# A change to a kernel

A Trainium2 kernel in Tile for eight cores. Each change is traced through the code before it is run; then its result is given, and at the end why.

## The inputs

From the reference program:

~~~python
D_MODEL = 2048
BATCH = 1
SEQ = 256
DEPTH = 1
N_META = 16
GRID_W = 64
C_HY = 1024
HY_ORDER = 2
HY_EMB = 33
HY_HID = 64
SHORT_K = 3
C_FN = 1024
FN_GROUPS = 4
C_NA = 1024
NA_HEADS = 16
NA_HEAD_DIM = C_NA // NA_HEADS
NA_KH_MAX = 8
NA_KW = 16
NA_QB = 16
NA_KU = 32
N_BRANCH = 3
EPS = 1e-6
NEG_INF = -1e30
SPLIT_SIZES = ((HY_ORDER + 1) * C_HY, C_HY, C_FN, C_FN, 3 * C_NA, C_NA, N_BRANCH * D_MODEL)
N_IN = sum(SPLIT_SIZES)
kernel_name = 'hybrid_hyena_fnet_natten_encoder'
_drawn_inputs = setup_float32
def setup_float32(seed: int = 0) -> dict:
    key = jax.random.key(0)
    ks = jax.random.split(key, 24)
    def nrm(k, shape, std):
        return std * jax.random.normal(k, shape, jnp.float32)
    L = SEQ + N_META
    decay0 = jnp.linspace(math.log(1e-2) / 1.5, math.log(1e-2) / 0.3, C_HY, dtype=jnp.float32)
    return {
        'x': nrm(ks[0], (BATCH, SEQ, D_MODEL), 1.0),
        'meta_tokens': nrm(ks[1], (N_META, D_MODEL), 1.0),
        'norm_g': 1.0 + nrm(ks[2], (DEPTH, D_MODEL), 0.02),
        'w_in': nrm(ks[3], (DEPTH, D_MODEL, N_IN), D_MODEL ** -0.5),
        'hy_conv_w': nrm(ks[4], (DEPTH, SHORT_K, (HY_ORDER + 1) * C_HY), SHORT_K ** -0.5),
        'hy_conv_b': nrm(ks[5], (DEPTH, (HY_ORDER + 1) * C_HY), 0.02),
        'hy_flt_w1': nrm(ks[6], (DEPTH, HY_EMB, HY_HID), HY_EMB ** -0.5),
        'hy_flt_b1': nrm(ks[7], (DEPTH, HY_HID), 0.1),
        'hy_flt_w2': nrm(ks[8], (DEPTH, HY_HID, HY_HID), HY_HID ** -0.5),
        'hy_flt_b2': nrm(ks[9], (DEPTH, HY_HID), 0.1),
        'hy_flt_w3': nrm(ks[10], (DEPTH, HY_HID, HY_HID), HY_HID ** -0.5),
        'hy_flt_b3': nrm(ks[11], (DEPTH, HY_HID), 0.1),
        'hy_flt_w4': nrm(ks[12], (DEPTH, HY_HID, HY_ORDER * 2 * C_HY), 0.5 * L ** -0.5),
        'hy_flt_freq': 1.0 + nrm(ks[13], (DEPTH, HY_HID), 0.1),
        'hy_decay': jnp.broadcast_to(decay0, (DEPTH, HY_ORDER, 2, C_HY)) + nrm(ks[14], (DEPTH, HY_ORDER, 2, C_HY), 0.1),
        'hy_skip': nrm(ks[15], (DEPTH, HY_ORDER, C_HY), 0.5),
        'na_rpb': nrm(ks[16], (DEPTH, NA_HEADS, 2 * NA_KH_MAX - 1, 2 * NA_KW - 1), 0.1),
        'na_meta_bias': nrm(ks[17], (DEPTH, NA_HEADS, N_META), 0.1),
        'w_branch_a': nrm(ks[18], (DEPTH, C_HY, D_MODEL), C_HY ** -0.5),
        'w_branch_b': nrm(ks[19], (DEPTH, C_FN, D_MODEL), C_FN ** -0.5),
        'w_branch_c': nrm(ks[20], (DEPTH, C_NA, D_MODEL), C_NA ** -0.5),
        'w_out': nrm(ks[21], (DEPTH, D_MODEL, D_MODEL), D_MODEL ** -0.5),
        'final_g': 1.0 + nrm(ks[22], (D_MODEL,), 0.02),
    }
def setup_float32(seed=0):
    import zlib
    import numpy as np
    out = dict(_drawn_inputs(seed))
    spreads = {}
    factors = {'norm_g': 4.802,
     'hy_conv_b': 3.776,
     'na_rpb': 50.936,
     'na_meta_bias': 173.157,
     'final_g': 22.656}
    for name, (base, spread) in spreads.items():
        noise = np.random.default_rng([zlib.crc32(name.encode()), seed]).standard_normal(out[name].shape)
        drawn = base * np.exp(spread * noise) if base else spread * noise
        out[name] = jnp.asarray(drawn.astype(out[name].dtype))
    for name, factor in factors.items():
        out[name] = (out[name] * factor).astype(out[name].dtype)
    return out
def setup_inputs():
    return {k: jnp.asarray(v).astype(jnp.bfloat16) for k, v in setup_float32(0).items()}
~~~

## The kernel

This version passes the check below. Lines that stand in the diff are not repeated here, as marked.

~~~python
import math
import ml_dtypes
import numpy as np
from concourse import bass, mybir
BF = mybir.dt.bfloat16
F32 = mybir.dt.float32
ACT = mybir.ActivationFunctionType
ALU = mybir.AluOpType
AX = mybir.AxisListType
L = 272
NM = 16
P = 128
ALL = ("core_a", "core_b", "hbm")
def input_shard_spec():
    return {
        "hy_decay": (None, None, None, ALL),
        "hy_skip": (None, None, ALL),
        "na_rpb": (None, ALL, None, None),
        "na_meta_bias": (None, ALL, None),
        "w_branch_a": (None, None, ALL),
        "w_branch_b": (None, None, ALL),
        "w_branch_c": (None, None, ALL),
        "w_out": (None, None, ALL),
        "final_g": (ALL,),
    }
def _bf(a):
    return np.ascontiguousarray(a.astype(np.float32).astype(ml_dtypes.bfloat16))
def _constants():
    pos = np.arange(L, dtype=np.float64)
    om = np.pi * (2 * np.arange(L, dtype=np.float64) + 1) / (2 * L)
    ang = pos[:, None] * om[None, :]
    fwd = np.stack([np.cos(ang), -np.sin(ang)], axis=1)
    inv = np.stack([np.cos(ang).T / L, -np.sin(ang).T / L], axis=1)
    a2 = 2 * np.pi * pos[:, None] * pos[None, NM:] / L
    seqm = np.stack([np.cos(a2), -np.sin(a2)], axis=1)
    c = np.arange(256, dtype=np.float64)
    ac = 2 * np.pi * c[:, None] * c[None, :] / 256
    s = 0.5 / math.sqrt(L * 256)
    chm = np.stack([np.cos(ac), np.sin(ac)], axis=1) * s
    chm = np.stack([chm[:, :, 0:128], chm[:, :, 128:256]], axis=0).reshape(2, 256, 256)
    f32 = np.float32
    t = np.linspace(0.0, 1.0, L, dtype=f32)
    bands = 16
    w = (2.0 * math.pi * np.arange(L, dtype=f32) / L)[:, None]
    f = np.linspace(1e-4, bands - 1, bands, dtype=f32)[None, :]
    feats = np.concatenate([t[:, None], np.cos(f * w), -np.sin(f * w)], axis=-1).T
    negt = np.zeros((128, 3), f32)
    for k in range(3):
        n = min(128, L - k * 128)
        negt[:n, k] = -t[k * 128:k * 128 + n]
    qc = np.arange(64)
    cs = np.clip(qc - 8, 0, 48)
    kc = np.arange(64)
    ok = (kc[None, :] >= cs[:, None]) & (kc[None, :] < cs[:, None] + 16)
    mask = np.where(ok, 0.0, -1e30)
    mask = np.concatenate([mask[::-1], mask[::-1]], axis=0)
    flip = np.zeros((128, 128))
    for b in (0, 64):
        flip[b + np.arange(64), b + 63 - np.arange(64)] = 1.0
    def main(m):
        n = m.shape[2]
        return _bf(m[:256].reshape(2, 128, 2, n).transpose(1, 0, 2, 3).reshape(128, 4, n))
    three = {}
    for n, m in (("fwd", fwd), ("inv", inv), ("seqm", seqm)):
        three[n] = main(m)
        three[n + "_t"] = _bf(m[256:])
    blk = (np.arange(128)[:, None] // 4 == np.arange(128)[None, :] // 4).astype(f32)
    fpad = np.zeros((128, L), f32)
    fpad[:33] = feats
    early = np.concatenate([np.concatenate([blk, negt, np.zeros((128, 1), f32)], 1).view(ml_dtypes.bfloat16),
                            _bf(np.eye(128)), _bf(fpad)], axis=1)
    late = np.concatenate([_bf(mask), _bf(flip)], axis=1)
    return dict(three, chm=_bf(chm), early=np.ascontiguousarray(early).view(f32), late=np.ascontiguousarray(late))
def kernel(tc, ins, outs):
    nc = tc.nc
    C = {k: nc.inline_tensor(v, name="cst_" + k) for k, v in _constants().items()}
# ... lines 77 to 97 stand in the diff
        negt = early[:, 128:131]
# ... lines 99 to 121 stand in the diff
        yg = {b: T((128, 8, 256), "yg_" + b) for b in "abc"}
        ms = [T((128, 256), "ms0"), T((128, 128), "ms1"), T((128, 128), "ms2")]
# ... lines 124 to 150 stand in the diff
                dst = xsn[h][:, :, 4 * j:4 * j + 4, :]
                src = p[:, j, :].rearrange("p (s t q) -> p s q t", s=2, q=4)
                if j == 0:
                    nc.vector.tensor_copy(dst, src)
                else:
                    nc.scalar.activation(dst, src, ACT.Copy)
        pmt = pt.tile([128, 4, 64], BF, name="pmt", tag="tp")
        for j in range(4):
            nc.tensor.transpose(pmt[:, j, :], xmg[:, j * 128:(j + 1) * 128], ident[0:64, 0:64])
        for h in range(2):
# ... lines 161 to 173 stand in the diff
            for h in range(2):
                gather(xn[h][:, 1:17].rearrange("p (r s) k t -> p r (s k t)", r=8),
                       xsn[h][:].rearrange("p s k t -> p (s k t)"), 8 + h)
            wz["u"] = T((128, 16, 128), "wz_u")
            nc.gpsimd.memset(wz["u"][0:1, 0, 0:1], 0.0)
            dec = T((128, 512), "dec")
            nc.gpsimd.dma_start(
# ... lines 181 to 198 stand in the diff
                in_=ins["hy_flt_w4"].rearrange("o h (q c) -> (o h) q c", c=1024)[:, :, bass.ds(pid * 128, 128)])
            cv = T((12, 128), "cv")
            nc.sync.dma_start(
                out=cv[0:9, :],
                in_=ins["hy_conv_w"].rearrange("o t (b c) -> (o t b) c", c=1024)[:, bass.ds(pid * 128, 128)])
            nc.sync.dma_start(
                out=cv[9:12, :],
                in_=ins["hy_conv_b"].rearrange("o (b c) -> (o b) c", c=1024)[:, bass.ds(pid * 128, 128)])
            loadw("mc", pid * 256 + 10240 + 4096, 256)
            loadw("x1", pid * 128 + 1024, 128)
            load3(fwd, "fwd", 272)
            loadw("x2", pid * 128 + 2048, 128)
            load3(inv, "inv", 272)
            loadw("hg", pid * 128 + 3072, 128)
            loadw("q", pid * 128 + 6144, 128)
            loadw("k", pid * 128 + 7168, 128)
            late = T((128, 192), "late")
            nc.sync.dma_start(out=late[:], in_=C["late"][:, :])
            mask = late[:, 0:64]
            flip = late[:, 64:192]
            rp = T((128, 2, 6, 64), "rp")
            for h in range(2):
                for lo in range(2):
                    nc.sync.dma_start(
                        out=rp[64 * lo:64 * lo + 64, h, :, :],
                        in_=bass.AP(ins["na_rpb"], h * 465 + (5 - lo) * 31 - 48, [[1, 64], [31, 6], [1, 64]]))
            mbt = T((128, 2, 16), "mbt")
            nc.sync.dma_start(
                out=mbt[:].rearrange("p h m -> p (h m)"),
                in_=ins["na_meta_bias"].rearrange("a h m -> a (h m)")[0, :].partition_broadcast(128))
# ... lines 229 to 235 stand in the diff
            loadw("fg", pid * 128 + 5120, 128)
            loadw("mb", pid * 256 + 10240 + 2048, 256)
# ... lines 238 to 302 stand in the diff
                nc.scalar.activation(acc[:, lo:L], p[:, lo:L], ACT.Identity, bias=cvT[:, 9 + b:10 + b], scale=cw(1))
                a = max(lo, 1)
                nc.vector.scalar_tensor_tensor(acc[:, a:L], p[:, a - 1:L - 1], cw(0), acc[:, a:L], ALU.mult, ALU.add)
                nc.vector.scalar_tensor_tensor(o[:, lo:L - 1], p[:, lo + 1:L], cw(2), acc[:, lo:L - 1], ALU.mult, ALU.add)
                nc.vector.tensor_copy(o[:, L - 1:L], acc[:, L - 1:L])
            def gate2(p, name):
                th = wk.tile([128, 256], F32, name="gth")
                nc.scalar.activation(th[:], p[:, 16:L], ACT.Tanh, scale=0.5)
                g = T((128, 256), name)
                nc.vector.scalar_tensor_tensor(g[:], th[:], 1.0, p[:, 16:L], ALU.add, ALU.mult)
                return g
            def to_tok(src, name):
                p = pt.tile([128, 3, 128], BF, name="ptt", tag="tp")
                for k in range(3):
                    nc.tensor.transpose(p[:, k, :], src[:, k * 128:(k + 1) * 128], ident)
                t = T((128, 3, 128), name)
                nc.scalar.activation(t[:], p[:], ACT.Copy)
                return t
            def spectrum(v, o):
                V = wk.tile([128, 2, 384], BF, name="Vs")
                for c in range(2):
# ... lines 324 to 331 stand in the diff
                kr = Kf[:, 0, o, :, :].rearrange("p a b -> p (a b)").unsqueeze(1).broadcast_to([128, 2, 384])
                ki = Kf[:, 1, o, :, :].rearrange("p a b -> p (a b)").unsqueeze(1).broadcast_to([128, 2, 384])
                nc.vector.tensor_tensor(t1[:], V[:], kr, ALU.mult)
                nc.vector.tensor_tensor(t2[:], V[:], ki, ALU.mult)
                R = wk.tile([128, 2, 3, 128], BF, name="spR")
                Rf = R[:].rearrange("p c a b -> p c (a b)")
# ... lines 338 to 463 stand in the diff
                for b in "acb":
                    p = pm.tile([128, n], F32, name="pb", tag="mx")
                    for r in range(8):
                        nc.tensor.matmul(p[:], wb[b][:, r, m * 128:(m + 1) * 128], yg[b][:, r, t0:t0 + n], start=(r == 0), stop=(r == 7))
                    t = wk.tile([128, 256], F32, name="mt_" + b)[:, 0:n]
                    nc.vector.scalar_tensor_tensor(t, tg[b, m][:, t0:t0 + n], 1.0, p[:], ALU.add, ALU.mult)
                    if acc is None:
                        acc = t
                    elif b == "c":
                        nc.vector.tensor_tensor(acc, acc, t, ALU.add)
                    else:
                        nc.vector.tensor_tensor(dst[:], acc, t, ALU.add)
            branches(0, 0, 256, ms[0])
            gather(mg[0][:], ms[0][:], 3)
            branches(1, 0, 128, ms[1])
            gather(mg[1][:], ms[1][:], 4)
            branches(1, 128, 128, ms[2])
            gather(mg[2][:], ms[2][:], 5)
            po_ = [pm.tile([128, 256], F32, name="pout%d" % t, tag="mx") for t in range(2)]
            for t in range(2):
                for r in range(8):
                    nc.tensor.matmul(po_[t][:], mg[0][:, r, t * 128:(t + 1) * 128], wo[:, 2 * r, :], start=(r == 0), stop=False)
            for t in range(2):
                for r in range(8):
                    nc.tensor.matmul(po_[t][:], mg[1 + t][:, r, :], wo[:, 2 * r + 1, :], start=False, stop=(r == 7))
                hf = wk.tile([128, 256], F32, name="hf")
                nc.vector.scalar_tensor_tensor(hf[:], po_[t][:], 0.5, xres[:, t, :], ALU.mult, ALU.add)
                jk = wk.tile([128, 256], BF, name="jk")
                nc.scalar.activation(jk[:], hf[:], ACT.Square, accum_out=hs[t][:, 128:129])
                nc.vector.tensor_tensor(hs[t][:].bitcast(BF)[:, 0:256], hf[:], fg[:], ALU.mult)
                nc.vector.memset(hs[t][:, 129:130], 0.0)
                gather(hg[t][:], hs[t][:], 6 + t)
            for t in range(2):
                tot = wk.tile([128, 1], F32, name="tot")
                nc.vector.tensor_reduce(tot[:], hg[t][:, :, 128], axis=AX.X, op=ALU.add)
                nc.vector.tensor_scalar(tot[:], tot[:], 1.0 / 2048.0, 1e-6, ALU.mult, ALU.add)
                fr = wk.tile([128, 1], F32, name="fr")
                nc.gpsimd.tensor_tensor(fr[:], tot[:], mhalf[:, 0:1], ALU.pow)
                hb = hg[t][:].bitcast(BF)
                oa = T((128, 5, 256), "oa%d" % t, tag=("wz_u", "wz_x1")[t])
                nc.vector.tensor_scalar(oa[:], hb[:, 0:5, 0:256], fr[:], None, ALU.mult)
                nc.sync.dma_start(out=out[0, t * 128:(t + 1) * 128, 0:1280], in_=oa[:].rearrange("p r c -> p (r c)"))
                ob = T((128, 3, 256), "ob%d" % t, tag=("wz_x2", "wz_hg")[t])
                nc.scalar.activation(ob[:], hb[:, 5:8, 0:256], ACT.Copy, scale=fr[:])
                nc.scalar.dma_start(out=out[0, t * 128:(t + 1) * 128, 1280:2048], in_=ob[:].rearrange("p r c -> p (r c)"))
~~~

## The check

Each version is built for the chip and then run in the instruction-level simulator with its race detector on. The run must end, and the outputs must be finite and agree with the reference within bounds. A version can fail by a data race, a semaphore race, a deadlock, NaN or inf, wrong values, a read of memory that it has not written, or a refusal by the build. The simulator fills memory that was never written with NaN and refuses most reads of bytes that still belong to an earlier tile. Tile gives a tile its slot at its first write; tiles of one tag take their slots in the order in which the code first writes them, while other ready work may be reordered; a deadlock over slots is found when the kernel is built.

## Change 1, to the kernel above

~~~diff
--- before.py
+++ after.py
@@ -77,21 +77,25 @@
     pid = nc.sync.partition_id()
     out = outs[0]
     win = ins["w_in"].rearrange("o (k p) n -> p (o k) n", p=128)
+    groups = [list(range(8))]
+    E = mybir.EngineType
     with (
         tc.sbuf_pool(name="sb", bufs=1) as sb,
         tc.sbuf_pool(name="wk", bufs=2) as wk,
-        tc.psum_pool(name="pz", bufs=2) as pz,
+        tc.psum_pool(name="pz", bufs=3) as pz,
         tc.psum_pool(name="pt", bufs=2) as pt,
-        tc.psum_pool(name="pm", bufs=4) as pm,
+        tc.psum_pool(name="pm", bufs=3) as pm,
+        tc.manual_schedule(engines={E.SP, E.Pool, E.PE}),
     ):
         def T(shape, name, dt=BF, tag=None):
             return sb.tile(list(shape), dt, name=name, tag=tag or name)
-        xm = T((64, 512), "xm")
-        nc.sync.dma_start(out=xm[:], in_=ins["meta_tokens"].rearrange("t (q c) -> (t q) c", q=4))
+        mm = nc.tensor.matmul
         xs = T((128, 512), "xs")
         nc.sync.dma_start(
             out=xs[:], in_=ins["x"].rearrange("o (r t) (q c) -> (o r) (t q) c", t=32, q=4)[bass.ds(pid, 1), :, :]
             .rearrange("r p c -> (r p) c"))
+        xm = T((64, 512), "xm")
+        nc.sync.dma_start(out=xm[:], in_=ins["meta_tokens"].rearrange("t (q c) -> (t q) c", q=4))
         early = T((128, 332), "early", F32)
         nc.scalar.dma_start(out=early[:], in_=C["early"][:, :])
         blk = early[:, 0:128]
@@ -99,23 +103,23 @@
         ident = early[:].bitcast(BF)[:, 264:392]
         feats = early[:].bitcast(BF)[0:33, 392:664]
         gB = T((128, 512), "gB")
-        nc.sync.dma_start(out=gB[:], in_=bass.AP(ins["norm_g"], 0, [[0, 32], [512, 4], [1, 512]]))
-        wz = {}
-        def loadw(key, col, n):
-            t = T((128, 16, n), "wz_" + key)
-            nc.sync.dma_start(out=t[:], in_=win[:, :, bass.ds(col, n)])
-            wz[key] = t
-        loadw("ma", pid * 256 + 10240, 256)
+        nc.scalar.dma_start(out=gB[:], in_=bass.AP(ins["norm_g"], 0, [[0, 32], [512, 4], [1, 512]]))
+        w1 = T((33, 64), "w1")
+        nc.scalar.dma_start(out=w1[:], in_=ins["hy_flt_w1"][0, :, :])
         sm = T((32, 64), "sm")
         nc.vector.memset(sm[:], 0.0)
         for i, n in enumerate(("hy_flt_b1", "hy_flt_b2", "hy_flt_b3", "hy_flt_freq")):
             nc.scalar.dma_start(out=sm[i:1 + i, :], in_=ins[n][:, :])
-        w1 = T((33, 64), "w1")
-        nc.scalar.dma_start(out=w1[:], in_=ins["hy_flt_w1"][0, :, :])
         w2 = T((64, 64), "w2")
         nc.scalar.dma_start(out=w2[:], in_=ins["hy_flt_w2"][0, :, :])
         w3 = T((64, 64), "w3")
         nc.scalar.dma_start(out=w3[:], in_=ins["hy_flt_w3"][0, :, :])
+        wz = {}
+        def loadw(key, col, n):
+            if key not in wz:
+                wz[key] = T((128, 16, n), "wz_" + key)
+            nc.sync.dma_start(out=wz[key][:], in_=win[:, :, bass.ds(col, n)])
+        loadw("ma", pid * 256 + 10240, 256)
         xn = [T((128, 17, 8, 16), "xn%d" % i) for i in range(2)]
         xsn = [T((128, 2, 8, 16), "xsn%d" % i) for i in range(2)]
         ys = {b: T((128, 256), "ys_" + b) for b in "abc"}
@@ -124,27 +128,42 @@
         mg = [T((128, 8, 256), "mg0"), T((128, 8, 128), "mg1"), T((128, 8, 128), "mg2")]
         hs = [T((128, 130), "hs%d" % i, F32) for i in range(2)]
         hg = [T((128, 8, 130), "hg%d" % i, F32) for i in range(2)]
+        fwd = T((128, 3, 2, 384), "fwd")
+        inv = T((128, 3, 2, 384), "inv")
+        seqm = T((128, 3, 2, 256), "seqm")
+        for t in (fwd, inv):
+            nc.gpsimd.memset(t[:, 0:2, :, 272:384], 0.0)
+            nc.gpsimd.memset(t[:, 2, :, :], 0.0)
+        nc.gpsimd.memset(seqm[:, 2, :, :], 0.0)
         mhalf = T((128, 2), "mhalf", F32)
         nc.vector.memset(mhalf[:], -0.5)
         ssq = T((128, 2), "ssq", F32)
         nc.vector.memset(ssq[:], 1.0)
+        sin0 = T((128, 1), "sin0")
+        nc.scalar.activation(sin0[:], mhalf[:, 0:1], ACT.Sin)
         junk = T((128, 512), "junk")
         xg = T((128, 512), "xg")
         xmg = T((64, 512), "xmg")
+        nc.vector.scalar_tensor_tensor(junk[:], xs[:], 1.0, xs[:], ALU.mult, ALU.mult, accum_out=ssq[:, 0:1])
         nc.vector.scalar_tensor_tensor(junk[0:64, :], xm[:], 1.0, xm[:], ALU.mult, ALU.mult, accum_out=ssq[0:64, 1:2])
-        nc.vector.scalar_tensor_tensor(junk[:], xs[:], 1.0, xs[:], ALU.mult, ALU.mult, accum_out=ssq[:, 0:1])
-        pss = pt.tile([128, 2], F32, name="pss", tag="tp")
-        nc.tensor.matmul(pss[:], blk, ssq[:], start=True, stop=True)
-        nc.vector.tensor_tensor(xmg[:], xm[:], gB[0:64, :], ALU.mult)
+        pwarm = pt.tile([128, 256], F32, name="pwarm", tag="tp")
+        def warm(n):
+            for _ in range(n):
+                mm(pwarm[:], ident, early[:].bitcast(BF)[:, 264:520], start=True, stop=True)
+        warm(4)
+        pss = pm.tile([128, 2], F32, name="pss", tag="mx")
+        mm(pss[:], blk, ssq[:], start=True, stop=True)
+        warm(6)
+        nc.vector.tensor_tensor(xg[:], xs[:], gB[:], ALU.mult)
         msq = T((128, 2), "msq", F32)
         nc.vector.tensor_scalar(msq[:], pss[:], 1.0 / 2048.0, 1e-6, ALU.mult, ALU.add)
         rstd = T((128, 2), "rstd", F32)
         nc.gpsimd.tensor_tensor(rstd[:], msq[:], mhalf[:], ALU.pow)
-        nc.vector.tensor_tensor(xg[:], xs[:], gB[:], ALU.mult)
+        nc.vector.tensor_tensor(xmg[:], xm[:], gB[0:64, :], ALU.mult)
         nc.vector.tensor_scalar(xg[:], xg[:], rstd[:, 0:1], None, ALU.mult)
         nc.vector.tensor_scalar(xmg[:], xmg[:], rstd[0:64, 1:2], None, ALU.mult)
         for h in range(2):
-            p = pt.tile([128, 2, 128], BF, name="ptx", tag="tp")
+            p = pm.tile([128, 2, 128], BF, name="ptx", tag="mx")
             for j in range(2):
                 nc.tensor.transpose(p[:, j, :], xg[:, (2 * h + j) * 128:(2 * h + j + 1) * 128], ident)
             for j in range(2):
@@ -161,13 +180,8 @@
             nc.vector.tensor_copy(
                 xn[h][:, 0, :, :].rearrange("p (j q) t -> p j q t", q=4),
                 pmt[:, 2 * h:2 * h + 2, :].rearrange("p j (t q) -> p j q t", q=4))
-        load_order = mybir.EngineType.SP, mybir.EngineType.Pool
-        groups = [list(range(8))]
         recvs = [xn[0][:, 1:17], xn[1][:, 1:17]] + [t[:] for t in (yg["a"], yg["b"], yg["c"], *mg, *hg)]
-        with (
-            tc.manual_schedule(engines=set(load_order)),
-            tc.collective(replica_groups=groups, shared_outs=recvs, sems=10) as cc,
-        ):
+        with tc.collective(replica_groups=groups, shared_outs=recvs, sems=10) as cc:
             def gather(dst, src, i):
                 inc = cc.remote_dma_broadcast_einops(dst, src, remote_sem=cc.sems[i], repeat="R p f -> S p R f")
                 cc.wait_inc(cc.sems[i], inc, acquire=[dst])
@@ -181,18 +195,24 @@
                 out=dec[:], in_=ins["hy_decay"].rearrange("a o d c -> a (o d c)")[0, :].partition_broadcast(128))
             skip = T((1, 256), "skip")
             nc.gpsimd.dma_start(out=skip[:], in_=ins["hy_skip"].rearrange("a o c -> a (o c)"))
-            fwd = T((128, 3, 2, 384), "fwd")
-            inv = T((128, 3, 2, 384), "inv")
-            nc.gpsimd.memset(fwd[:, :, :, 272:384], 0.0)
-            nc.gpsimd.memset(inv[:, :, :, 272:384], 0.0)
-            upad = T((128, 384), "upad")
-            x1pad = T((128, 384), "x1pad")
-            nc.gpsimd.memset(upad[:, 272:384], 0.0)
-            nc.gpsimd.memset(x1pad[:, 272:384], 0.0)
+            h3 = T((64, 384), "h3")
+            nc.gpsimd.memset(h3[:, 272:384], 0.0)
+            pads = {}
+            for n in ("upad", "x1pad", "vT"):
+                pads[n] = T((128, 384), n)
+                nc.gpsimd.memset(pads[n][:, 272:384], 0.0)
+            qz = T((128, 2, 256), "qz")
+            nc.gpsimd.memset(qz[:], 0.0)
+            Vz = T((128, 2, 3, 128), "Vz")
+            nc.gpsimd.memset(Vz[:], 0.0)
+            pes = T((128, 4, 384), "pes")
+            nc.gpsimd.memset(pes[:, :, 272:384], 0.0)
+            fT = T((128, 2, 384), "fT")
+            nc.gpsimd.memset(fT[:, :, 272:384], 0.0)
             def load3(dst, name, n):
                 nc.sync.dma_start(out=dst[:, 0:2, :, 0:n].rearrange("p k c j -> p (k c) j"), in_=C[name][:, :, :])
                 nc.sync.dma_start(out=dst[0:16, 2, :, 0:n], in_=C[name + "_t"][:, :, :])
-            nc.sync.dma_start(out=wz["u"][:], in_=win[:, :, bass.ds(pid * 128, 128)])
+            loadw("u", pid * 128, 128)
             w4 = T((64, 4, 128), "w4")
             nc.sync.dma_start(
                 out=w4[:],
@@ -229,7 +249,6 @@
             loadw("v", pid * 128 + 8192, 128)
             loadw("ng", pid * 128 + 9216, 128)
             loadw("fn", (pid // 2) * 256 + 4096, 256)
-            seqm = T((128, 3, 2, 256), "seqm")
             load3(seqm, "seqm", 256)
             chm = T((128, 2, 256), "chm")
             nc.sync.dma_start(out=chm[:], in_=C["chm"].rearrange("h (k p) n -> h p k n", p=128)[bass.ds(pid % 2, 1), :, :, :].rearrange("h p k n -> (h p) k n"))
@@ -238,65 +257,26 @@
             wb = {b: T((128, 8, 256), "wb_" + b) for b in "acb"}
             for b in "acb":
                 nc.sync.dma_start(out=wb[b][:], in_=ins["w_branch_" + b].rearrange("o (k p) n -> p (o k) n", p=128))
-            psm = pt.tile([64, 32], BF, name="psm", tag="tp")
-            nc.tensor.transpose(psm[:], sm[:], ident[0:32, 0:32])
-            fb = T((64, 32), "fb", F32)
-            nc.vector.tensor_copy(fb[:], psm[:])
-            fq = T((64, 1), "fq", F32)
-            nc.vector.tensor_scalar(fq[:], fb[:, 3:4], 1.0 / (2.0 * math.pi), None, ALU.mult)
-            MAGIC = 12582912.0
-            hprev = feats
-            for i, w in enumerate((w1, w2, w3)):
-                ph = pm.tile([64, L], F32, name="ph", tag="mx")
-                nc.tensor.matmul(ph[:], w[:], hprev, start=True, stop=True)
-                u_ = T((64, L), "mlp_u%d" % i, F32, tag="mlp_u")
-                nc.vector.tensor_scalar(u_[:], ph[:], fb[:, i:1 + i], fq[:], ALU.add, ALU.mult)
-                r_ = T((64, L), "mlp_r%d" % i, F32, tag="mlp_r")
-                nc.vector.tensor_scalar(r_[:], u_[:], MAGIC, MAGIC, ALU.add, ALU.subtract)
-                nc.vector.tensor_tensor(u_[:], u_[:], r_[:], ALU.subtract)
-                h_ = wk.tile([64, L], BF, name="mlp_h")
-                nc.scalar.activation(h_[:], u_[:], ACT.Sin, scale=6.2831845)
-                hprev = h_[:]
-            ad = T((128, 512), "ad", F32)
-            nc.vector.scalar_tensor_tensor(ad[:], dec[:], -1.0, dec[:], ALU.mult, ALU.max)
-            kk = T((128, 3, 4, 128), "kk")
-            ksum = T((128, 3, 2, 128), "ksum")
-            kdif = T((128, 3, 2, 128), "kdif")
-            for k in range(3):
-                n = 16 if k == 2 else 128
-                pk = pm.tile([128, 512], F32, name="pk", tag="mx")
-                nc.tensor.matmul(pk[0:n, :], hprev[:, k * 128:k * 128 + n], w4[:].rearrange("h q c -> h (q c)"), start=True, stop=True)
-                ex = wk.tile([128, 512], F32, name="ex")
-                nc.scalar.activation(ex[0:n, :], ad[0:n, :], ACT.Exp, scale=negt[0:n, k:k + 1])
-                nc.vector.tensor_tensor(kk[0:n, k, :, :].rearrange("p q c -> p (q c)"), pk[0:n, :], ex[0:n, :], ALU.mult)
-                if k == 0:
-                    nc.vector.tensor_copy(
-                        kk[0:1, 0, :, :].rearrange("p (o d) c -> p o d c", d=2)[:, :, 1, :],
-                        skip[:].rearrange("p (o c) -> p o c", o=2))
-                kv = kk[0:n, k, :, :].rearrange("p (o d) c -> p o d c", d=2)
-                nc.gpsimd.tensor_tensor(ksum[0:n, k, :, :], kv[:, :, 0, :], kv[:, :, 1, :], ALU.add)
-                nc.gpsimd.tensor_tensor(kdif[0:n, k, :, :], kv[:, :, 1, :], kv[:, :, 0, :], ALU.subtract)
-            Kf = T((128, 2, 2, 3, 128), "Kf")
-            for m in range(3):
-                pK = pm.tile([128, 2, 256], F32, name="pK", tag="mx")
-                for c in range(2):
-                    src = ksum if c == 0 else kdif
-                    for k in range(3):
-                        n = 16 if k == 2 else 128
-                        nc.tensor.matmul(
-                            pK[:, c, :], fwd[0:n, k, c, m * 128:(m + 1) * 128],
-                            src[0:n, k, :, :].rearrange("p o c -> p (o c)"), start=(k == 0), stop=(k == 2))
-                nc.scalar.activation(Kf[:, 0, :, m, :], pK[:, 0, :].rearrange("p (o c) -> p o c", o=2), ACT.Copy)
-                nc.vector.tensor_copy(Kf[:, 1, :, m, :], pK[:, 1, :].rearrange("p (o c) -> p o c", o=2))
-            def zproj(key, c0=0, lo=0):
+            def zhalf(p, key, c0, lo, h):
+                w = wz[key]
+                for i in range(8):
+                    j, q = i // 4, i % 4
+                    mm(p[:, lo:L].rearrange("p (s t) -> p s t", t=16), w[:, 4 * q + 2 * h + j, c0:c0 + 128],
+                       xn[h][:, lo // 16:17, i, :], start=(h == 0 and i == 0), stop=(h == 1 and i == 7))
+            def zproj(key, c0=0, lo=0, between=None):
                 p = pz.tile([128, L], F32, name="pzt", tag="z")
-                w = wz[key]
-                for i in range(16):
-                    h, j, q = i // 8, (i // 4) % 2, i % 4
-                    nc.tensor.matmul(
-                        p[:, lo:L].rearrange("p (s t) -> p s t", t=16), w[:, 4 * q + 2 * h + j, c0:c0 + 128],
-                        xn[h][:, lo // 16:17, 4 * j + q, :], start=(i == 0), stop=(i == 15))
+                zhalf(p, key, c0, lo, 0)
+                if between:
+                    between()
+                zhalf(p, key, c0, lo, 1)
                 return p
+            tg = {}
+            def gate(p, b, m):
+                t = T((128, 256), "tg_%s%d" % (b, m))
+                nc.scalar.activation(t[:], p[:, 16:L], ACT.Tanh, scale=0.5)
+                tg[b, m] = t
+            def merge_gate(b, m, between=None):
+                gate(zproj("m" + b, m * 128, 16, between), b, m)
             def short_conv(p, b, o, lo):
                 cw = lambda t: cvT[:, 3 * t + b:1 + 3 * t + b]
                 acc = wk.tile([128, L], F32, name="cacc")
@@ -324,8 +304,7 @@
                     pv = pm.tile([128, 3, 128], F32, name="pv", tag="mx")
                     for m in range(3):
                         for k in range(3):
-                            n = 16 if k == 2 else 128
-                            nc.tensor.matmul(pv[:, m, :], fwd[0:n, k, c, m * 128:(m + 1) * 128], v[0:n, k, :], start=(k == 0), stop=(k == 2))
+                            mm(pv[:, m, :], fwd[:, k, c, m * 128:(m + 1) * 128], v[:, k, :], start=(k == 0), stop=(k == 2))
                     nc.scalar.activation(V[:, c, :], pv[:].rearrange("p a b -> p (a b)"), ACT.Copy)
                 t1 = wk.tile([128, 2, 384], BF, name="sp1")
                 t2 = wk.tile([128, 2, 384], BF, name="sp2")
@@ -338,126 +317,178 @@
                 nc.vector.tensor_tensor(Rf[:, 0, :], t1[:, 0, :], t2[:, 1, :], ALU.add)
                 nc.vector.tensor_tensor(Rf[:, 1, :], t1[:, 1, :], t2[:, 0, :], ALU.subtract)
                 return R
-            tg = {}
-            def merge_gate(b, m):
-                p = zproj("m" + b, m * 128, 16)
-                t = T((128, 256), "tg_%s%d" % (b, m))
-                nc.scalar.activation(t[:], p[:, 16:L], ACT.Tanh, scale=0.5)
-                tg[b, m] = t
-            merge_gate("a", 0)
-            merge_gate("a", 1)
-            pcv = pt.tile([128, 12], BF, name="pcv", tag="tp")
-            nc.tensor.transpose(pcv[:], cv[:], ident[0:12, 0:12])
+            psm = pt.tile([64, 32], BF, name="psm", tag="tp")
+            nc.tensor.transpose(psm[:], sm[:], ident[0:32, 0:32])
+            fb = T((64, 32), "fb", F32)
+            nc.vector.tensor_copy(fb[:], psm[:])
+            fq = T((64, 1), "fq", F32)
+            nc.vector.tensor_scalar(fq[:], fb[:, 3:4], 1.0 / (2.0 * math.pi), None, ALU.mult)
+            MAGIC = 12582912.0
+            sins = []
+            def sine_layer(i, w, h_in, h_out):
+                ph = pm.tile([64, L], F32, name="ph", tag="mx")
+                mm(ph[:], w[:], h_in, start=True, stop=True)
+                u_ = T((64, L), "mlp_u%d" % i, F32, tag="mlp_u")
+                nc.vector.tensor_scalar(u_[:], ph[:], fb[:, i:1 + i], fq[:], ALU.add, ALU.mult)
+                r_ = T((64, L), "mlp_r%d" % i, F32, tag="mlp_r")
+                nc.vector.tensor_scalar(r_[:], u_[:], MAGIC, MAGIC, ALU.add, ALU.subtract)
+                nc.vector.tensor_tensor(u_[:], u_[:], r_[:], ALU.subtract)
+                sins.append(nc.scalar.activation(h_out, u_[:], ACT.Sin, scale=6.2831845))
+            hh = [wk.tile([64, L], BF, name="mlp_h") for _ in range(2)]
+            sine_layer(0, w1, feats, hh[0][:])
+            warm(10)
+            pa_ = [pz.tile([128, L], F32, name="pzt", tag="z") for _ in range(2)]
+            zhalf(pa_[0], "ma", 0, 16, 0)
+            sine_layer(1, w2, hh[0][:], hh[1][:])
+            zhalf(pa_[1], "ma", 128, 16, 0)
+            zhalf(pa_[0], "ma", 0, 16, 1)
+            sine_layer(2, w3, hh[1][:], h3[:, 0:L])
+            zhalf(pa_[1], "ma", 128, 16, 1)
+            with tc.issue_after(sins[-1].ins):
+                for m in range(2):
+                    gate(pa_[m], "a", m)
+            ad = T((128, 512), "ad", F32)
+            nc.vector.scalar_tensor_tensor(ad[:], dec[:], -1.0, dec[:], ALU.mult, ALU.max)
+            kk = T((128, 3, 4, 128), "kk")
+            ksum = T((128, 3, 2, 128), "ksum")
+            kdif = T((128, 3, 2, 128), "kdif")
             cvT = T((128, 12), "cvT", F32)
-            nc.vector.tensor_copy(cvT[:], pcv[:])
-            pu = zproj("u")
+            def filters():
+                pcv = pt.tile([128, 12], BF, name="pcv", tag="tp")
+                nc.tensor.transpose(pcv[:], cv[:], ident[0:12, 0:12])
+                nc.vector.tensor_copy(cvT[:], pcv[:])
+                for k in range(3):
+                    pk = pm.tile([128, 512], F32, name="pk", tag="mx")
+                    mm(pk[:], h3[:, k * 128:(k + 1) * 128], w4[:].rearrange("h q c -> h (q c)"), start=True, stop=True)
+                    ex = wk.tile([128, 512], F32, name="ex")
+                    with tc.issue_after(sins[-1].ins):
+                        nc.scalar.activation(ex[:], ad[:], ACT.Exp, scale=negt[:, k:k + 1])
+                    nc.vector.tensor_tensor(kk[:, k, :, :].rearrange("p q c -> p (q c)"), pk[:], ex[:], ALU.mult)
+                    if k == 0:
+                        nc.vector.tensor_copy(
+                            kk[0:1, 0, :, :].rearrange("p (o d) c -> p o d c", d=2)[:, :, 1, :],
+                            skip[:].rearrange("p (o c) -> p o c", o=2))
+                    kv = kk[:, k, :, :].rearrange("p (o d) c -> p o d c", d=2)
+                    nc.vector.tensor_tensor(ksum[:, k, :, :], kv[:, :, 0, :], kv[:, :, 1, :], ALU.add)
+                    nc.vector.tensor_tensor(kdif[:, k, :, :], kv[:, :, 1, :], kv[:, :, 0, :], ALU.subtract)
+            pu = zproj("u", between=filters)
+            upad, x1pad, vT = pads["upad"], pads["x1pad"], pads["vT"]
             short_conv(pu, 0, upad, 0)
+            merge_gate("c", 0)
             uT = to_tok(upad, "uT")
-            merge_gate("c", 0)
+            merge_gate("c", 1)
             px1 = zproj("x1")
             short_conv(px1, 1, x1pad, 0)
-            x1T = to_tok(x1pad, "x1T")
-            merge_gate("c", 1)
+            Kf = T((128, 2, 2, 3, 128), "Kf")
+            for m in range(3):
+                pK = pm.tile([128, 2, 256], F32, name="pK", tag="mx")
+                for c in range(2):
+                    src = ksum if c == 0 else kdif
+                    for k in range(3):
+                        mm(pK[:, c, :], fwd[:, k, c, m * 128:(m + 1) * 128],
+                           src[:, k, :, :].rearrange("p o c -> p (o c)"), start=(k == 0), stop=(k == 2))
+                nc.scalar.activation(Kf[:, 0, :, m, :], pK[:, 0, :].rearrange("p (o c) -> p o c", o=2), ACT.Copy)
+                nc.vector.tensor_copy(Kf[:, 1, :, m, :], pK[:, 1, :].rearrange("p (o c) -> p o c", o=2))
             R1 = spectrum(uT, 0)
             px2 = zproj("x2")
             x2 = T((128, L), "x2c")
             short_conv(px2, 2, x2, 16)
+            x1T = to_tok(x1pad, "x1T")
             pc = pm.tile([128, 3, 128], F32, name="pc", tag="mx")
             for m in range(3):
                 for i in range(6):
                     k, c = i // 2, i % 2
-                    n = 16 if k == 2 else 128
-                    nc.tensor.matmul(pc[:, m, :], inv[0:n, k, c, m * 128:(m + 1) * 128], R1[0:n, c, k, :], start=(i == 0), stop=(i == 5))
+                    mm(pc[:, m, :], inv[:, k, c, m * 128:(m + 1) * 128], R1[:, c, k, :], start=(i == 0), stop=(i == 5))
             z2 = T((128, 3, 128), "z2")
             nc.vector.tensor_tensor(z2[:], pc[:], x1T[:], ALU.mult)
             phg = zproj("hg", 0, 16)
             sg = gate2(phg, "sg_a")
-            xg = T((128, 256), "xg")
-            nc.vector.scalar_tensor_tensor(xg[:], sg[:], 0.5, x2[:, 16:L], ALU.mult, ALU.mult)
+            xga = T((128, 256), "xga")
+            nc.vector.scalar_tensor_tensor(xga[:], sg[:], 0.5, x2[:, 16:L], ALU.mult, ALU.mult)
             R2 = spectrum(z2, 1)
             pq = zproj("q", 0, 16)
-            qT = T((128, 256), "qT")
-            nc.scalar.activation(qT[:], pq[:, 16:L], ACT.Copy, scale=0.125)
+            nc.scalar.activation(qz[0:64, 0, :], pq[0:64, 16:L], ACT.Copy, scale=0.125)
+            nc.vector.tensor_scalar(qz[64:128, 1, :], pq[64:128, 16:L], 0.125, None, ALU.mult)
             pk_ = zproj("k")
             kT = T((128, L), "kT")
             nc.vector.tensor_copy(kT[:], pk_[:])
             pya = pm.tile([128, 256], F32, name="pya", tag="mx")
             for i in range(6):
                 k, c = i // 2, i % 2
-                n = 16 if k == 2 else 128
-                nc.tensor.matmul(pya[:], R2[0:n, c, k, :], inv[0:n, k, c, 16:272], start=(i == 0), stop=(i == 5))
-            nc.vector.tensor_tensor(ys["a"][:], pya[:], xg[:], ALU.mult)
+                mm(pya[:], R2[:, c, k, :], inv[:, k, c, 16:272], start=(i == 0), stop=(i == 5))
+            nc.vector.tensor_tensor(ys["a"][:], pya[:], xga[:], ALU.mult)
             gather(yg["a"][:], ys["a"][:], 0)
+            nc.vector.tensor_tensor(
+                rp[:].rearrange("p h j c -> p (h j) c"), rp[:].rearrange("p h j c -> p (h j) c"),
+                mask.unsqueeze(1).broadcast_to([128, 12, 64]), ALU.add)
             pv_ = zproj("v")
-            vT = T((128, L), "vT")
-            nc.scalar.activation(vT[:], pv_[:], ACT.Copy)
+            nc.scalar.activation(vT[:, 0:L], pv_[:], ACT.Copy)
+            def scores(h, t):
+                ps = pm.tile([128, L], F32, name="ps", tag="mx")
+                mm(ps[:], qz[:, h, t * 128:(t + 1) * 128], kT[:], start=True, stop=False)
+                mm(ps[:, 16:L], flip, rp[:, h, 2 - 2 * t:6 - 2 * t, :].rearrange("p j c -> p (j c)"), start=False, stop=False)
+                mm(ps[:, 0:16], ident, mbt[:, h, :], start=False, stop=True)
+                nmx = wk.tile([128, 1], F32, name="nmx")
+                nc.vector.tensor_reduce(nmx[:], ps[:], axis=AX.X, op=ALU.max, negate=True)
+                pe = pes[:, 2 * h + t, 0:L]
+                sme = wk.tile([128, 1], F32, name="sme")
+                nc.scalar.activation(pe, ps[:], ACT.Exp, bias=nmx[:], accum_out=sme[:])
+                rs = wk.tile([128, 1], F32, name="rs")
+                nc.vector.reciprocal(rs[:], sme[:])
+                nc.vector.tensor_scalar(pe, pe, rs[:], None, ALU.mult)
+            PT = T((128, 2, 3, 256), "PT")
+            def probs(h):
+                ptp = pt.tile([128, 3, 256], BF, name="ptp", tag="tp")
+                for t in range(2):
+                    for k in range(3):
+                        nc.tensor.transpose(ptp[:, k, t * 128:(t + 1) * 128], pes[:, 2 * h + t, k * 128:(k + 1) * 128], ident)
+                if h == 0:
+                    nc.scalar.activation(PT[:, h, :, :], ptp[:], ACT.Copy)
+                else:
+                    nc.vector.tensor_copy(PT[:, h, :, :], ptp[:])
+            for h in range(2):
+                for t in range(2):
+                    scores(h, t)
+            png = zproj("ng", 0, 16)
+            sgc = gate2(png, "sg_c")
             ptv = pt.tile([128, 3, 128], BF, name="ptv", tag="tp")
             for k in range(3):
-                n = 16 if k == 2 else 128
-                nc.tensor.transpose(ptv[0:n, k, :], vT[:, k * 128:k * 128 + n], ident)
-            V = T((128, 3, 128), "Vtok")
-            nc.vector.tensor_copy(V[:, 0:2, :], ptv[:, 0:2, :])
-            nc.vector.tensor_copy(V[0:16, 2, :], ptv[0:16, 2, :])
-            nc.gpsimd.tensor_tensor(
-                rp[:].rearrange("p h j c -> p (h j) c"), rp[:].rearrange("p h j c -> p (h j) c"),
-                mask.unsqueeze(1).broadcast_to([128, 12, 64]), ALU.add)
-            png = zproj("ng", 0, 16)
-            sgc = gate2(png, "sg_c")
-            PT = T((128, 2, 3, 256), "PT")
+                nc.tensor.transpose(ptv[:, k, :], vT[:, k * 128:(k + 1) * 128], ident)
             for h in range(2):
-                ptp = pt.tile([128, 3, 256], BF, name="ptp", tag="tp")
-                for t in range(2):
-                    ps = pm.tile([128, L], F32, name="ps", tag="mx")
-                    nc.tensor.matmul(ps[:], qT[64 * h:64 * h + 64, t * 128:(t + 1) * 128], kT[64 * h:64 * h + 64, :], start=True, stop=False)
-                    nc.tensor.matmul(ps[:, 16:L], flip, rp[:, h, 2 - 2 * t:6 - 2 * t, :].rearrange("p j c -> p (j c)"), start=False, stop=False)
-                    nc.tensor.matmul(ps[:, 0:16], ident, mbt[:, h, :], start=False, stop=True)
-                    nmx = wk.tile([128, 1], F32, name="nmx")
-                    nc.vector.tensor_reduce(nmx[:], ps[:], axis=AX.X, op=ALU.max, negate=True)
-                    pe = wk.tile([128, L], BF, name="pe")
-                    sme = wk.tile([128, 1], F32, name="sme")
-                    nc.scalar.activation(pe[:], ps[:], ACT.Exp, bias=nmx[:], accum_out=sme[:])
-                    rs = wk.tile([128, 1], F32, name="rs")
-                    nc.vector.reciprocal(rs[:], sme[:])
-                    nc.vector.tensor_scalar(pe[:], pe[:], rs[:], None, ALU.mult)
-                    for k in range(3):
-                        n = 16 if k == 2 else 128
-                        nc.tensor.transpose(ptp[0:n, k, t * 128:(t + 1) * 128], pe[:, k * 128:k * 128 + n], ident)
-                nc.scalar.activation(PT[:, h, 0:2, :], ptp[:, 0:2, :], ACT.Copy)
-                nc.vector.tensor_copy(PT[0:16, h, 2, :], ptp[0:16, 2, :])
-            po = pm.tile([128, 256], F32, name="po", tag="mx")
-            for h in range(2):
-                for k in range(3):
-                    n = 16 if k == 2 else 128
-                    nc.tensor.matmul(po[64 * h:64 * h + 64, :], V[0:n, k, 64 * h:64 * h + 64], PT[0:n, h, k, :], start=(k == 0), stop=(k == 2))
-            nc.vector.scalar_tensor_tensor(ys["c"][:], po[:], 0.5, sgc[:], ALU.mult, ALU.mult)
-            gather(yg["c"][:], ys["c"][:], 1)
+                nc.vector.tensor_copy(Vz[:, h, :, 64 * h:64 * h + 64], ptv[:, :, 64 * h:64 * h + 64])
             wo = T((128, 16, 256), "wo", tag="wz_ma")
             nc.sync.dma_start(out=wo[:], in_=ins["w_out"].rearrange("o (k p) n -> p (o k) n", p=128))
             xres = T((128, 2, 256), "xres", tag="xg")
             nc.sync.dma_start(out=xres[:], in_=ins["x"].rearrange("o (t p) n -> p (o t) n", p=128)[:, :, bass.ds(pid * 256, 256)])
             fg = T((128, 256), "fgain", tag="junk")
             nc.sync.dma_start(out=fg[:], in_=ins["final_g"][:].partition_broadcast(128))
-            fT = T((128, 2, L), "fT", tag="xs")
-            for c in range(2):
-                pf = zproj("fn", c * 128)
-                nc.scalar.activation(fT[:, c, :], pf[:], ACT.Copy)
+            pf = zproj("fn", 0, between=lambda: probs(0))
+            nc.scalar.activation(fT[:, 0, 0:L], pf[:], ACT.Copy)
+            pf = zproj("fn", 128, between=lambda: probs(1))
+            nc.scalar.activation(fT[:, 1, 0:L], pf[:], ACT.Copy)
+            def attend():
+                po = pm.tile([128, 256], F32, name="po", tag="mx")
+                for i in range(6):
+                    h, k = i // 3, i % 3
+                    mm(po[:], Vz[:, h, k, :], PT[:, h, k, :], start=(i == 0), stop=(i == 5))
+                nc.vector.scalar_tensor_tensor(ys["c"][:], po[:], 0.5, sgc[:], ALU.mult, ALU.mult)
+                gather(yg["c"][:], ys["c"][:], 1)
+            pfg = zproj("fg", 0, 16, between=attend)
+            sgb = gate2(pfg, "sg_b")
             A = T((128, 3, 256), "A", tag="gB")
             for k in range(3):
-                n = 16 if k == 2 else 128
                 pa = pm.tile([128, 256], F32, name="pa", tag="mx")
                 for c in range(2):
-                    nc.tensor.matmul(pa[0:n, :], fT[:, c, k * 128:k * 128 + n], chm[:, c, :], start=(c == 0), stop=(c == 1))
-                nc.vector.tensor_copy(A[0:n, k, :], pa[0:n, :])
-            pfg = zproj("fg", 0, 16)
-            sgb = gate2(pfg, "sg_b")
-            pyb = pm.tile([128, 256], F32, name="pyb", tag="mx")
-            for i in range(6):
-                k, c = i // 2, i % 2
-                n = 16 if k == 2 else 128
-                nc.tensor.matmul(pyb[:], A[0:n, k, c * 128:(c + 1) * 128], seqm[0:n, k, c, :], start=(i == 0), stop=(i == 5))
-            nc.vector.tensor_tensor(ys["b"][:], pyb[:], sgb[:], ALU.mult)
-            gather(yg["b"][:], ys["b"][:], 2)
-            merge_gate("b", 0)
+                    mm(pa[:], fT[:, c, k * 128:(k + 1) * 128], chm[:, c, :], start=(c == 0), stop=(c == 1))
+                nc.vector.tensor_copy(A[:, k, :], pa[:])
+            def seq_dft():
+                pyb = pm.tile([128, 256], F32, name="pyb", tag="mx")
+                for i in range(6):
+                    k, c = i // 2, i % 2
+                    mm(pyb[:], A[:, k, c * 128:(c + 1) * 128], seqm[:, k, c, :], start=(i == 0), stop=(i == 5))
+                nc.vector.tensor_tensor(ys["b"][:], pyb[:], sgb[:], ALU.mult)
+                gather(yg["b"][:], ys["b"][:], 2)
+            merge_gate("b", 0, between=seq_dft)
             merge_gate("b", 1)
             def branches(m, t0, n, dst):
                 acc = None
~~~

### Trace

1. The hunks in order.
   - Pools: `pz` goes 2→3 and `pm` 4→3, with `pt` at 2. `manual_schedule` now covers SP, Pool and PE from the start.
   - The loads of `xs`/`xm` swap, and `gB` and `w1` move to the ACT queue. `loadw` reuses an existing `wz[key]`.
   - `fwd`, `inv` and `seqm` are made early with zeroed tails. `sin0` and `pwarm` (tag `tp`) are new; `pss` and `ptx` move to tag `mx`.
   - New padded tiles: `h3`, `vT`, `qz`, `Vz`, `pes`, and `fT` under its own tag.
   - `zproj` is split into `zhalf` with a `between` callback; `gate` is split out.
   - The filter MLP moves later and gains `issue_after`. `ksum`/`kdif` and the `rp` mask add move from Pool to DVE.
   - Attention uses K=128 operands. `xga` replaces the second `xg`. `A`, `pa` and `pyb` use 128 rows.

2. PSUM: 3+2+3 = 8 banks, one tile per bank. It fits.

3. Does `pwarm` block tag `tp`? It holds one of two slots until `warm(10)`. `pmt` and then `psm` pass through the other slot, each released by a DVE copy needing no later PE work. `pcv` comes after `warm(10)`. The operand `264:520` of `early` lies inside its 664 bf16 columns (identity, then `fpad`), which is finite. Closed.

4. Are the `zhalf` indices right? For h=0, i=0: w row 0, xn[0] row 0, start. For i=5: j=1, q=1, w row 4+0+1=5, xn row 5, as the old `4*j+q`. For h=1, i=7: w row 12+2+1=15, stop. The groups of `pa_[0]` and `pa_[1]` interleave in different `pz` banks, so one group's start flag cannot clear the other's bits; the Trainium skill's PSUM page confines that clearing to one bank.

5. Can PE order deadlock? The order is ph0, `pa_[0]` h0, ph1, `pa_[1]` h0, `pa_[0]` h1, ph2, `pa_[1]` h1. The gates queue behind the third Sin, which needs ph2, already ahead on PE. `pu` takes the third `z` slot. `filters` writes `cvT` before `short_conv` reads it. `pc` needs R1 and `x1T`, both fed by earlier PE work. The four `ps` tiles rotate through three slots, each freed by DVE and ACT. At the end `po_` needs two of three `mx` slots. No cycle.

6. Can Pool or SP block? Pool zeros unique tiles, waits for `msq`, sends `xsn`, and then clears one byte pair of `wz["u"]`, which SP's `loadw("u")` follows. Nothing feeding the sends needs that load. `wo` waits for the readers of `ma`, early on PE. Closed.

7. Are the padded rows all written? `h3[:, 272:384]` is zero, so `pk` rows 16..127 for k=2 are 0. `negt` is 0 there, so `ex` is 1 and `kk` is 0. `fwd[:, 2]` is zeroed, then rows 0:16 are loaded. `inv` is alike, and `seqm[:, 2]` too. `upad`, `x1pad`, `vT`, `pes` and `fT` all have columns 272:384 zeroed before full 128-column reads. `R` rows for k=2 beyond 16 come from zero columns of `fwd`. No NaN enters.

8. Is the attention algebra kept? `qz[0:64,0]` and `qz[64:128,1]` carry the heads and the rest is 0, so K=128 with `kT` gives one head. `Vz[:,h,:,64h:64h+64]` gives one head's output channels, so six accumulations into `po` equal the two old half outputs. `ptp` is written on all rows before each full copy.

9. Does SBUF still hold everything? Every tile is printed, so the sum can be formed, in bytes per partition.
   - Weights `wz`: 9·4096 + 4·8192 = 69632; `wb` 12288.
   - Communication: `xn` 8704, `xsn` 1024, `ys` 1536, `yg` 12288, `ms` 1024, `mg` 8192, `hs` 1088 padded, `hg` 8320. Sum 42176.
   - Front: `xs`, `xm`, `junk`, `xg`, `xmg` 5120, `early` 1344, `gB` (sized by `A`) 1536, `w1`, `sm`, `w2`, `w3` 512. Sum 8512.
   - Tables: `fwd`, `inv` 9216, `seqm` 3072, `chm` 1024, `late` 384. Sum 13696.
   - Inputs: `dec` 1024, `skip` 512, `w4` 1024, `cv` 256, `rp` 1536, `mbt` 64. Sum 4416.
   - Padded: `h3` 768, three pads 2304, `qz` 1024, `Vz` 1536, `pes` 3072, `fT` 1536. Sum 10240.
   - Filters: `fb` 128, `mlp_u`/`mlp_r` 2176, `ad` 2048, `kk` 3072, `ksum`/`kdif` 3072, `cvT` 64, `Kf` 3072. Sum 13632.
   - Rest: `tg` 3072, `uT`, `x1T`, `z2` 2304, `x2c`, `kT` 1088, three `sg` 1536, `xga` 512, `PT` 3072, six small tiles at 32 = 192. Sum 11776.
   - `sb` total: 186368.

10. `wk`, two buffers per tag: `cacc` 1088, `gth` 1024, `Vs`/`sp1`/`sp2`/`spR` 6144, `mlp_h` 544, `ex` 2048, three `mt_` 3072, `hf` 1024, `jk` 512, five small 160. That is 15616, doubled 31232. Total 217600.

11. The limit: the Trainium skill's SBUF page gives 224 KiB per partition less 16 KiB of descriptor scratch, about 208 KiB = 212992. The new total is 4608 over.

12. Check against the passing version: growth is `h3` 768, `vT` 224, `qz` for `qT` 512, `Vz` for `Vtok` 768, `pes` for two `pe` 1984, `fT` out of tag `xs` 1472, `xga` 512, `sin0` 32, in all 6272. The old total is then 211328, under 212992 by 1664, which agrees with its passing. If the three `mt_` tiles shared one tag, both totals drop by 4096, leaving the new one at 213504, still 512 over.

13. Forecast: the dataflow, slots and padding close. The space sum does not: on the stated budget the pools exceed SBUF, met at build time before anything runs. The doubt is in the approximate limit, against a 2% overrun.

Verdict before the run: the build refuses it (chance of passing: 42 in 100).

### Result

The version was refused by the build.

~~~text
ValueError: Not enough space for pool "wk" with 30.5 kb per partition, max_allocated=0 in MemoryType.SB. There was 25.84375 kb per partition left
Pool allocated at kernel.py:98
~~~

## Trying a fix

Steps 9 to 11 found it. The message's 30.5 kb is step 10's 31232 bytes for "wk"; 25.84375 kb is 26464, so 4768 bytes are missing. `PT` can take dead `kk`'s 3072, and `mt_c` and `mt_b`, never live together, can share two slots, saving 2048.

~~~diff
--- before.py
+++ after.py
@@ -437,5 +437,5 @@
                 nc.vector.reciprocal(rs[:], sme[:])
                 nc.vector.tensor_scalar(pe, pe, rs[:], None, ALU.mult)
-            PT = T((128, 2, 3, 256), "PT")
+            PT = T((128, 2, 3, 256), "PT", tag="kk")
             def probs(h):
                 ptp = pt.tile([128, 3, 256], BF, name="ptp", tag="tp")
@@ -497,5 +497,5 @@
                     for r in range(8):
                         nc.tensor.matmul(p[:], wb[b][:, r, m * 128:(m + 1) * 128], yg[b][:, r, t0:t0 + n], start=(r == 0), stop=(r == 7))
-                    t = wk.tile([128, 256], F32, name="mt_" + b)[:, 0:n]
+                    t = wk.tile([128, 256], F32, name="mt_" + b, tag="mt_a" if b == "a" else "mt_cb")[:, 0:n]
                     nc.vector.scalar_tensor_tensor(t, tg[b, m][:, t0:t0 + n], 1.0, p[:], ALU.add, ALU.mult)
                     if acc is None:
~~~

The two edits free 5120 bytes against 4768, leaving 352. `PT` waits only for the DVE reads of `kk` in `filters`, long before `probs`, and both copies fill it before `attend` reads. The `c` product is consumed by its add before `b` needs a slot, while `mt_a` stays apart, so no cycle arises. The remaining risk is a fault in the reordered dataflow that the refusal hid, or a small later allocation. Chance of passing: 84 in 100.

The patched version passed the check.

The run confirms that the pools now fit; it was not run on a chip. The patch cures the fault by really using less SBUF. "never live together" is too strong: nothing printed orders the `b` product after `c`'s add, but two slots can hold both. It gives up the separate double buffers of `c` and `b` and ties `PT` to `kk`'s readers. Putting `hf` and `gth` under one tag would save 2048; no run tested that, or either edit alone.

## Why change 1 failed

The rule that decides the case, as the message shows it for `wk`: a pool's padded tags, each times its `bufs`, must fit in what the pools made before it and still open leave. Here `wk` comes after `sb`, and the change let `sb` grow by 7360 bytes, through padded tiles and tiles under their own tags. Step 12's 6272 is the growth of both pools together, since `wk` lost the 1088 bytes of the two `pe` buffers.

Of the `wk` tiles, the change takes away `pe` and adds no tag. In the passing kernel they fitted because `fT` used the tag `xs`, the second `xg` shared its tag, and `qT`, `Vtok` and `pe` were smaller.

On a chip. The build refuses this version, so no program exists and nothing reaches a chip.

The trace in hindsight. The forecast was right: steps 9 to 12 decided it.

Step 11, "The new total is 4608 over", is false: the overrun is 4768. It used the skill page's approximate 208 KiB. With step 9's 186368, which recounts correctly, the message implies a budget of 212832, 160 less; no printed line accounts for the 160.

Step 12, "under 212992 by 1664", inherits this: against 212832 the margin is 1504. Its "512 over" for a shared `mt_` tag becomes 672. The growth of 6272 recounts.

The result settles the doubts over the limit and over shared `mt_` tags: three separate tags are needed for 30.5 kb. Steps 3 to 8 were not run in this version, but the patched version, which differs only in the tags of `PT` and of the `mt_` tiles, passed the check.

Two asides of the trace are false, without effect on the forecast. In step 1 only `gB` moves to the ACT queue, since `w1` was already loaded by `nc.scalar.dma_start` and only comes earlier. In step 5 the matmuls of `pc` read `inv` and `R1` alone; `x1T` is read afterwards, with `pc`, to make `z2`.

To carry over. When a change pads tiles or gives them their own tags in a nearly full SBUF, add up every tag in bytes times `bufs`, and recover the old version's margin from the growth. Treat the skill page's 208 KiB as approximate, since a little less was available here.
